# A change to a kernel

A Trainium2 kernel in Tile. Each change is traced through the code before it is run; then its result is given, and at the end why.

## The inputs

From the reference program:

~~~python
D_MODEL = 1024
BATCH = 1
SEQ = 256
DEPTH = 2
GRID_W = 64
NA_HEADS = 4
NA_HEAD_DIM = 64
NA_KH = 8
NA_KW = 16
NA_QB = 16
MLA_HEADS = 4
MLA_Q_LORA = 256
MLA_KV_LORA = 128
MLA_NOPE = 64
MLA_ROPE = 32
MLA_V = 64
GQA_HEADS = 8
GQA_KV_HEADS = 2
GQA_HEAD_DIM = 64
N_BRANCHES = 3
FFN_HIDDEN = -(-8 * D_MODEL // (3 * 256)) * 256
Q_BLOCK = 128
ROPE_THETA = 10000.0
AXIAL_THETA = 10000.0
NORM_EPS = 1e-6
N_MOD = 6
kernel_name = "hybrid_na_mla_gqa_encoder"
_drawn_inputs = setup_inputs
def setup_inputs(seed: int = 0) -> dict:
    key = jax.random.key(seed)
    ks = jax.random.split(key, 24)
    f32 = jnp.float32
    def w(k, shape, fan_in):
        return jax.random.normal(k, shape, f32) * fan_in ** -0.5
    def gain(k, shape):
        return 1.0 + 0.02 * jax.random.normal(k, shape, f32)
    L, D = DEPTH, D_MODEL
    return {
        "x": jax.random.normal(ks[0], (BATCH, SEQ, D), f32),
        "c": jax.random.normal(ks[1], (BATCH, D), f32),
        "ada_w": w(ks[2], (L, D, N_MOD * D), D),
        "ada_b": 0.02 * jax.random.normal(ks[3], (L, N_MOD * D), f32),
        "norm_mix_g": gain(ks[4], (L, D)),
        "norm_ffn_g": gain(ks[5], (L, D)),
        "w_in": w(ks[6], (L, D, _in_cols()), D),
        "na_rpb": 0.1 * jax.random.normal(ks[7], (L, NA_HEADS, 2 * NA_KH - 1, 2 * NA_KW - 1), f32),
        "mla_q_norm_g": gain(ks[8], (L, MLA_Q_LORA)),
        "mla_kv_norm_g": gain(ks[9], (L, MLA_KV_LORA)),
        "mla_w_uq": w(ks[10], (L, MLA_Q_LORA, MLA_HEADS * (MLA_NOPE + MLA_ROPE)), MLA_Q_LORA),
        "mla_w_ukv": w(ks[11], (L, MLA_KV_LORA, MLA_HEADS * (MLA_NOPE + MLA_V)), MLA_KV_LORA),
        "gqa_q_norm_g": gain(ks[12], (L, GQA_HEAD_DIM)),
        "gqa_k_norm_g": gain(ks[13], (L, GQA_HEAD_DIM)),
        "w_br_na": w(ks[14], (L, NA_HEADS * NA_HEAD_DIM, D), NA_HEADS * NA_HEAD_DIM),
        "w_br_mla": w(ks[15], (L, MLA_HEADS * MLA_V, D), MLA_HEADS * MLA_V),
        "w_br_gqa": w(ks[16], (L, GQA_HEADS * GQA_HEAD_DIM, D), GQA_HEADS * GQA_HEAD_DIM),
        "w_out": w(ks[17], (L, D, D), D),
        "ffn_w_gate_up": w(ks[18], (L, D, 2 * FFN_HIDDEN), D),
        "ffn_w_down": w(ks[19], (L, FFN_HIDDEN, D), FFN_HIDDEN),
        "final_norm_g": gain(ks[20], (D,)),
    }
def setup_inputs(seed=0):
    import zlib
    import numpy as np
    out = dict(_drawn_inputs(seed))
    spreads = {}
    factors = {'norm_mix_g': 6.47,
     'norm_ffn_g': 3.02,
     'na_rpb': 4.574,
     'mla_q_norm_g': 8.0,
     'mla_kv_norm_g': 8.0,
     'gqa_q_norm_g': 8.0,
     'gqa_k_norm_g': 8.0,
     'final_norm_g': 2.969}
    for name, (base, spread) in spreads.items():
        noise = np.random.default_rng([zlib.crc32(name.encode()), seed]).standard_normal(out[name].shape)
        drawn = base * np.exp(spread * noise) if base else spread * noise
        out[name] = __import__('jax').numpy.asarray(drawn.astype(out[name].dtype))
    for name, factor in factors.items():
        out[name] = (out[name] * factor).astype(out[name].dtype)
    return out
~~~

## The kernel

This version passes the check below.

~~~python
from contextlib import ExitStack
import numpy as np
import concourse.bass as bass
import concourse.tile as tile
from concourse import mybir
from concourse._compat import with_exitstack
F32 = mybir.dt.float32
F32R = mybir.dt.float32r
AF = mybir.ActivationFunctionType
ALU = mybir.AluOpType
AX = mybir.AxisListType
P = 128
L = 2
S = 256
D = 1024
NT = S // P
KC = D // P
W = 64
EPS = 1e-6
NEG = -3.0e38
FF = 2816
FFC = FF // P
LAG = 4
DEF = 5
@with_exitstack
def encoder_kernel(ctx: ExitStack, tc: tile.TileContext, x, consts, cols, rows, ada_b, rpb, ada_w, w_in,
                   w_uq, w_ukv, w_na, w_mla, w_gqa, w_out, w_gu, w_dn, fng, out):
    nc = tc.nc
    cpool = ctx.enter_context(tc.tile_pool(name="cpool", bufs=1))
    act = ctx.enter_context(tc.tile_pool(name="act", bufs=2))
    rawp = ctx.enter_context(tc.tile_pool(name="rawp", bufs=4))
    spl = ctx.enter_context(tc.tile_pool(name="spl", bufs=6))
    s4p = ctx.enter_context(tc.tile_pool(name="s4p", bufs=13))
    s2p = ctx.enter_context(tc.tile_pool(name="s2p", bufs=3))
    tmp = ctx.enter_context(tc.tile_pool(name="tmp", bufs=5))
    ppl = ctx.enter_context(tc.tile_pool(name="ppl", bufs=4))
    modp = ctx.enter_context(tc.tile_pool(name="modp", bufs=2))
    smp = ctx.enter_context(tc.tile_pool(name="smp", bufs=4))
    psmm = ctx.enter_context(tc.tile_pool(name="psmm", bufs=4, space=bass.MemoryType.PSUM))
    pstp = ctx.enter_context(tc.tile_pool(name="pstp", bufs=3, space=bass.MemoryType.PSUM))
    pso = ctx.enter_context(tc.tile_pool(name="pso", bufs=1, space=bass.MemoryType.PSUM))
    uid = [0]
    def nm(s):
        uid[0] += 1
        return f"{s}_{uid[0]}"
    def t4(shape, dtype=F32):
        return s4p.tile(shape, dtype, tag="s4", name=nm("s4"))
    def t2(shape, dtype=F32):
        return tmp.tile(shape, dtype, tag="tm", name=nm("tm"))
    def sm(n):
        return smp.tile([P, n], F32, tag=f"sm{n}", name=nm("sm"))
    def tpb():
        return pstp.tile([P, 512], F32, tag="tp", name=nm("tp"))
    x_sb = cpool.tile([P, NT, D], F32, name="x_sb")
    NCOL = cols.shape[1]
    cols_sb = cpool.tile([P, NCOL], F32, name="cols_sb")
    nc.sync.dma_start(cols_sb, cols)
    NCON = consts.shape[1]
    con = cpool.tile([P, NCON], F32, name="con")
    nc.sync.dma_start(con, consts)
    for t in range(NT):
        nc.sync.dma_start(x_sb[:, t, :], x[t * P:(t + 1) * P, :])
    o = 0
    axC = con[:, o:o + 128].rearrange("p (t d) -> p t d", t=NT); o += 128
    axS = con[:, o:o + 128].rearrange("p (t d) -> p t d", t=NT); o += 128
    mlC = con[:, o:o + 64].rearrange("p (t d) -> p t d", t=NT); o += 64
    mlS = con[:, o:o + 64].rearrange("p (t d) -> p t d", t=NT); o += 64
    mask = con[:, o:o + 64]; o += 64
    ident = con[:, o:o + P]; o += P
    ones = cpool.tile([P, P], F32, name="ones")
    nc.vector.memset(ones, 1.0)
    nhalf = cpool.tile([P, 8], F32, name="nhalf")
    nc.vector.memset(nhalf, -0.5)
    sc = cpool.tile([P, KC], F32, name="sc")
    nc.scalar.activation(sc, cols_sb[:, 0:KC], AF.Silu)
    def colp(l, kind, j0, n):
        base = KC + l * 64 + {"b": 0, "gm": 48, "gf": 56}[kind]
        return cols_sb[:, base + j0: base + j0 + n]
    def rstd_of(ms, n):
        r = sm(n)
        nc.gpsimd.tensor_tensor(out=r, in0=ms, in1=nhalf[:, 0:n], op=ALU.pow)
        return r
    mods = {}
    def col_mod(l, m, j0, n, acc):
        if (l, m) not in mods:
            mods[(l, m)] = modp.tile([P, KC], F32, tag=f"c{m}", name=nm("cm"))
        dst = mods[(l, m)][:, j0:j0 + n]
        ps = tpb()
        pv = ps.rearrange("p (j q) -> p j q", j=4)
        for j in range(n):
            nc.tensor.transpose(pv[:, j, :], acc[:, j * P:(j + 1) * P], ident)
        red = sm(4)[:, 0:n]
        nc.vector.tensor_reduce(out=red, in_=pv[:, 0:n, :], op=ALU.add, axis=AX.X)
        bcol = colp(l, "b", m * KC + j0, n)
        if m in (1, 4):
            r2 = sm(4)[:, 0:n]
            nc.vector.tensor_tensor(out=r2, in0=red, in1=bcol, op=ALU.add)
            g = colp(l, "gm" if m == 1 else "gf", j0, n)
            nc.vector.scalar_tensor_tensor(out=dst, in0=r2, scalar=1.0, in1=g, op0=ALU.add, op1=ALU.mult)
        else:
            nc.vector.tensor_tensor(out=dst, in0=red, in1=bcol, op=ALU.add)
    def ada_acc(acc, raw, kc0, nk):
        for j in range(nk):
            kc = kc0 + j
            if kc == 0:
                nc.vector.tensor_scalar_mul(acc, raw[:, j, :], sc[:, 0:1])
            else:
                nc.vector.scalar_tensor_tensor(out=acc, in0=raw[:, j, :], scalar=sc[:, kc:kc + 1], in1=acc,
                                               op0=ALU.mult, op1=ALU.add)
    def ada_quarter(l, m, q):
        c0 = m * D + q * 256
        raws = []
        for u in range(2):
            raw = t4([P, 4, 256])
            nc.sync.dma_start(raw, ada_w[l, u * 512:(u + 1) * 512, c0:c0 + 256].rearrange("(k p) n -> p k n", p=P))
            raws.append(raw)
        if m == 1:
            acc = modp.tile([P, 512], F32, tag="acc", name=nm("acc"))[:, 0:256]
            for u in range(2):
                ada_acc(acc, raws[u], 4 * u, 4)
            col_mod(l, m, q * 2, 2, acc)
        else:
            if (l, m) not in mods:
                mods[(l, m)] = modp.tile([P, KC], F32, tag=f"c{m}", name=nm("cm"))
            ps = tpb()
            for kc in range(KC):
                nc.tensor.matmul(ps[0:1, 0:256], sc[:, kc:kc + 1], raws[kc // 4][:, kc % 4, :], start=(kc == 0),
                                 stop=(kc == KC - 1))
            row = smp.tile([1, 256], F32, tag="row", name=nm("row"), bufs=1)
            nc.scalar.copy(row, ps[0:1, 0:256])
            pc = tpb()
            for j in range(2):
                nc.tensor.matmul(pc[:, j:j + 1], row[0:1, j * P:(j + 1) * P], ones[0:1, 0:1], start=True, stop=True)
            nc.vector.tensor_tensor(out=mods[(l, m)][:, q * 2:q * 2 + 2], in0=pc[:, 0:2],
                                    in1=colp(l, "b", m * KC + q * 2, 2), op=ALU.add)
    def ada_units(l, m, hf, row):
        st = {}
        def unit(u):
            def go():
                if u == 0:
                    st["acc"] = modp.tile([P, 512], F32, tag="acc", name=nm("acc"))
                raw = rawp.tile([P, 2, 512], F32, tag="raw", name=nm("raw"))
                c0 = m * D + hf * 512
                nc.sync.dma_start(raw, ada_w[l, u * 256:(u + 1) * 256, c0:c0 + 512].rearrange("(k p) n -> p k n", p=P))
                ada_acc(st["acc"], raw, 2 * u, 2)
                if u == 3:
                    fin()
            return go
        def fin():
            acc = st["acc"]
            if not row:
                col_mod(l, m, hf * 4, 4, acc)
                return
            if hf == 0:
                mods[(l, m)] = modp.tile([P, D], F32, tag="G", name=nm("G"))
            bb = t2([P, 512])
            c0 = m * D + hf * 512
            nc.sync.dma_start(bb, ada_b[l, c0:c0 + 512].partition_broadcast(P))
            ps = tpb()
            nc.tensor.matmul(ps, ones, acc, start=True, stop=True)
            nc.vector.tensor_tensor(out=mods[(l, m)][:, hf * 512:(hf + 1) * 512], in0=ps, in1=bb, op=ALU.add)
        return [unit(u) for u in range(4)]
    def act_tiles():
        return (act.tile([P, KC, S], F32R, tag="hi", name=nm("hi")),
                act.tile([P, KC, S], F32R, tag="lo", name=nm("lo")))
    def split_to(hi_ap, lo_ap, src):
        nc.scalar.copy(hi_ap, src)
        nc.vector.tensor_tensor(out=lo_ap, in0=src, in1=hi_ap.bitcast(F32), op=ALU.subtract)
    def sumsq(t, hf, ss):
        junk = t2([P, 512])
        nc.scalar.activation(junk, x_sb[:, t, hf * 512:(hf + 1) * 512], AF.Square, scale=1.0 / 32.0,
                             accum_out=ss[:, hf:hf + 1])
    def x_rstd(t, ss):
        ms = sm(1)
        nc.gpsimd.tensor_scalar(out=ms, in0=ss[:, 0:1], scalar1=ss[:, 1:2], scalar2=EPS, op0=ALU.add, op1=ALU.add)
        return rstd_of(ms, 1)
    def x_transposed(t, r, hf):
        xs = t2([P, 512])
        nc.vector.tensor_scalar_mul(xs, x_sb[:, t, hf * 512:(hf + 1) * 512], r)
        ps = tpb()
        pv = ps.rearrange("p (j q) -> p j q", j=4)
        for j in range(4):
            nc.tensor.transpose(pv[:, j, :], xs[:, j * P:(j + 1) * P], ident)
        return pv
    def modulate(t, kc0, n, xT, A, B, hT):
        full = t2([P, 512])
        fv = full.rearrange("p (j q) -> p j q", j=4)
        for j in range(n + 1):
            if j < n:
                kc = kc0 + j
                nc.scalar.activation(fv[:, j, :], xT[:, j, :], AF.Identity, scale=A[:, kc:kc + 1], bias=B[:, kc:kc + 1])
            if j >= 1:
                kc = kc0 + j - 1
                split_to(hT[0][:, kc, t * P:(t + 1) * P], hT[1][:, kc, t * P:(t + 1) * P], fv[:, j - 1, :])
    def norm_half(t, r, hf, A, B, hT):
        modulate(t, hf * 4, 4, x_transposed(t, r, hf), A, B, hT)
    items = []
    def add(srcs, nk, n, mm, post=None, pre=()):
        items.append(dict(srcs=srcs, nk=nk, n=n, mm=mm, post=post, pre=list(pre)))
        return items[-1]
    def load_split(it):
        nk, n = it["nk"], it["n"]
        raw = rawp.tile([P, 2, 512], F32, tag="raw", name=nm("raw"))
        c = 0
        for src in it["srcs"]:
            w = src.shape[1]
            nc.sync.dma_start(raw[:, 0:nk, c:c + w], src.rearrange("(k p) n -> p k n", p=P))
            c += w
        hi = spl.tile([P, 2, 512], F32R, tag="whi", name=nm("whi"))
        lo = spl.tile([P, 2, 512], F32R, tag="wlo", name=nm("wlo"))
        split_to(hi[:, 0:nk, 0:n], lo[:, 0:nk, 0:n], raw[:, 0:nk, 0:n])
        it["w"] = (hi, lo)
    def group(units_src, nkc, n, lhs, post, kc0=0, pres=None):
        ps = {}
        nu = (nkc + 1) // 2
        for u in range(nu):
            nk = min(2, nkc - 2 * u)
            def mm(t, it, u=u, nk=nk):
                if u == 0:
                    ps[t] = psmm.tile([P, 512], F32, tag="mm", name=nm("mm"))
                hi, lo = it["w"]
                for j in range(nk):
                    kc = 2 * u + j
                    first, last = kc == 0, kc == nkc - 1
                    nc.tensor.matmul(ps[t][:, 0:n], lhs(t, 0, kc), hi[:, j, 0:n], start=first, stop=False)
                    nc.tensor.matmul(ps[t][:, 0:n], lhs(t, 0, kc), lo[:, j, 0:n], start=False, stop=False)
                    nc.tensor.matmul(ps[t][:, 0:n], lhs(t, 1, kc), hi[:, j, 0:n], start=False, stop=last)
            pf = None
            if u == nu - 1:
                pf = lambda t: post(t, ps[t])
            add(units_src(u), nk, n, mm, pf)
    def lhs_of(T, off=0):
        return lambda t, part, kc: T[part][:, off + kc, t * P:(t + 1) * P]
    def kslice(w2d, c0, n):
        return lambda u: [w2d[u * 256:(u + 1) * 256, c0:c0 + n]]
    side = {}
    flush = set()
    cur = [0]
    deferred = []
    def later(k, fn):
        deferred.append((cur[0] + k, fn))
    def run_due(now):
        due = [f for d, f in deferred if d <= now]
        deferred[:] = [(d, f) for d, f in deferred if d > now]
        for f in due:
            f()
    def at(i, fn):
        side.setdefault(i, []).append(fn)
    ssn = {}
    def new_ss(key):
        ssn[key] = {t: smp.tile([P, 2], F32, tag="ss", name=nm("ss")) for t in range(NT)}
        return ssn[key]
    state = {}
    def layer(l):
        st = state.setdefault(l, {})
        if "hT" not in st:
            st["hT"] = None
        i0 = len(items)
        def params():
            rw = cpool.tile([P, 512], F32, tag="rw", name=nm("rw"))
            nc.sync.dma_start(rw, rows[l].partition_broadcast(P))
            st["rw"] = rw
            for nme, g0 in (("q", 384), ("k", 448)):
                gC = cpool.tile([P, NT, 64], F32, tag=f"gC{nme}", name=nm("gC"))
                gS = cpool.tile([P, NT, 64], F32, tag=f"gS{nme}", name=nm("gS"))
                g = rw[:, g0:g0 + 64]
                nc.gpsimd.tensor_tensor(out=gC, in0=axC, in1=g.unsqueeze(1).to_broadcast([P, NT, 64]), op=ALU.mult)
                gSv = gS.rearrange("p t (a b i) -> p t a b i", a=2, b=2)
                axv = axS.rearrange("p t (a b i) -> p t a b i", a=2, b=2)
                gv = g.rearrange("p (a b i) -> p a b i", a=2, b=2)
                for t in range(NT):
                    for b in range(2):
                        nc.gpsimd.tensor_tensor(out=gSv[:, t, :, b, :], in0=axv[:, t, :, b, :], in1=gv[:, :, 1 - b, :],
                                                op=ALU.mult)
                st["gC" + nme], st["gS" + nme] = gC, gS
            st["ml_s"] = smp.tile([P, NT, 2], F32, tag="mls", name=nm("mls"))
            st["kpe"] = cpool.tile([P, NT, 32], F32, tag="kpe", name=nm("kpe"))
            st["rq"] = cpool.tile([P, NT, 8], F32, tag="rq", name=nm("rq"))
        def na_bias():
            st["bias"] = []
            for t in range(NT):
                hk = t4([P, 16, W])
                for r in range(2):
                    base = rpb[l, 2 * t + r]
                    src = bass.AP(tensor=base.tensor, offset=base.offset, ap=[[1, W], [127, 16], [1, W]])
                    nc.sync.dma_start(hk[r * W:(r + 1) * W], src)
                b = t4([P, 16, W])
                rev = bass.AP(tensor=hk.tensor, offset=hk.offset + W - 1, ap=[list(hk.ap[0]), [W, 16], [-1, W]])
                nc.gpsimd.tensor_tensor(out=b, in0=rev, in1=mask.unsqueeze(1).to_broadcast([P, 16, W]), op=ALU.add)
                st["bias"].append(b)
        def lazy(key, shape):
            if key not in st:
                st[key] = t4(shape)
            return st[key]
        win = w_in[l]
        def post_g1(t, ps):
            c = t2([P, 416])
            nc.scalar.copy(c, ps[:, 0:416])
            junk = t2([P, 512])
            s = sm(2)
            nc.scalar.activation(junk[:, 0:256], c[:, 0:256], AF.Square, scale=1.0 / 16.0, accum_out=s[:, 0:1])
            nc.scalar.activation(junk[:, 256:384], c[:, 256:384], AF.Square, scale=float(128.0 ** -0.5),
                                 accum_out=s[:, 1:2])
            ms = sm(2)
            nc.vector.tensor_scalar_add(ms, s, EPS)
            r = rstd_of(ms, 2)
            rw = st["rw"]
            cn = t2([P, 384])
            nc.vector.scalar_tensor_tensor(out=cn[:, 0:256], in0=c[:, 0:256], scalar=r[:, 0:1], in1=rw[:, 0:256],
                                           op0=ALU.mult, op1=ALU.mult)
            nc.vector.scalar_tensor_tensor(out=cn[:, 256:384], in0=c[:, 256:384], scalar=r[:, 1:2], in1=rw[:, 256:384],
                                           op0=ALU.mult, op1=ALU.mult)
            def b_():
                tpt = tpb()
                tv = tpt.rearrange("p (j q) -> p j q", j=4)
                for j in range(3):
                    nc.tensor.transpose(tv[:, j, :], cn[:, j * P:(j + 1) * P], ident)
                cT = t4([P, 2, 3, P], F32R)
                st.setdefault("cT", {})[t] = cT
                split_to(cT[:, 0], cT[:, 1], tv[:, 0:3, :])
            later(DEF, b_)
            kr = c[:, 384:416]
            kpe = st["kpe"][:, t, :]
            a = sm(32)
            nc.gpsimd.tensor_tensor(out=a, in0=kr, in1=mlC[:, t, :], op=ALU.mult)
            b = sm(32)
            for h in range(2):
                nc.gpsimd.tensor_tensor(out=b[:, h * 16:(h + 1) * 16], in0=kr[:, (1 - h) * 16:(2 - h) * 16],
                                        in1=mlS[:, t, h * 16:(h + 1) * 16], op=ALU.mult)
            nc.gpsimd.tensor_tensor(out=kpe, in0=a, in1=b, op=ALU.add)
        def post_ga(t, ps):
            q = t2([P, 512])
            nc.scalar.copy(q, ps)
            def b_():
                tpt = tpb()
                tv = tpt.rearrange("p (j q) -> p j q", j=4)
                for j in range(4):
                    nc.tensor.transpose(tv[:, j, :], q[:, j * P:(j + 1) * P], ident)
                nc.scalar.copy(lazy("qkT", [P, 4, S])[:, :, t * P:(t + 1) * P], tv)
            later(DEF, b_)
        def rope64(dst, tmpv, xin, C, Sg, H):
            xv = xin.rearrange("p (h d) -> p h d", h=H)
            nc.vector.tensor_tensor(out=dst.rearrange("p (h d) -> p h d", h=H), in0=xv,
                                    in1=C.unsqueeze(1).to_broadcast([P, H, 64]), op=ALU.mult)
            x5 = xin.rearrange("p (h a b i) -> p h a b i", h=H, a=2, b=2)
            t5 = tmpv.rearrange("p (h a b i) -> p h a b i", h=H, a=2, b=2)
            s4 = Sg.rearrange("p (a b i) -> p a b i", a=2, b=2)
            for b in range(2):
                nc.vector.tensor_tensor(out=t5[:, :, :, b, :], in0=x5[:, :, :, 1 - b, :],
                                        in1=s4[:, :, b, :].unsqueeze(1).to_broadcast([P, H, 2, 16]), op=ALU.mult)
            nc.vector.tensor_tensor(out=dst, in0=dst, in1=tmpv, op=ALU.add)
        def post_gc(t, ps):
            g = lazy("gcv", [P, NT, 512])[:, t, :]
            nc.scalar.copy(g, ps)
            k = g[:, 256:384]
            junk = t2([P, 512])
            nc.scalar.activation(junk[:, 0:128], k, AF.Square, scale=0.125)
            ssk = sm(2)
            nc.vector.tensor_reduce(out=ssk, in_=junk[:, 0:128].rearrange("p (h d) -> p h d", h=2), op=ALU.add, axis=AX.X)
            ms = sm(2)
            nc.vector.tensor_scalar_add(ms, ssk, EPS)
            r = rstd_of(ms, 2)
            rt = t2([P, 512])
            rope64(rt[:, 0:128], rt[:, 128:256], k, st["gCk"][:, t, :], st["gSk"][:, t, :], 2)
            kd = rt[:, 256:512].rearrange("p (h u d) -> p h u d", h=2, u=2)
            for u in range(2):
                nc.vector.tensor_tensor(out=kd[:, :, u, :], in0=rt[:, 0:128].rearrange("p (h d) -> p h d", h=2),
                                        in1=r.unsqueeze(2).to_broadcast([P, 2, 64]), op=ALU.mult)
            def b_():
                tpt = tpb()
                tv = tpt.rearrange("p (j q) -> p j q", j=4)
                for j in range(2):
                    nc.tensor.transpose(tv[:, j, :], rt[:, 256 + j * P:256 + (j + 1) * P], ident)
                if t == 0:
                    st["kcT"] = s2p.tile([P, 2, S], F32, tag="s2", name=nm("kcT"))
                nc.scalar.copy(st["kcT"][:, :, t * P:(t + 1) * P], tv[:, 0:2, :])
            later(DEF, b_)
        def post_gd(t, ps):
            q = t2([P, 512])
            nc.scalar.copy(q, ps)
            a = t2([P, 512])
            nc.scalar.activation(a, q, AF.Square, scale=0.125)
            ssq = sm(8)
            nc.vector.tensor_reduce(out=ssq, in_=a.rearrange("p (h d) -> p h d", h=8), op=ALU.add, axis=AX.X)
            ms = sm(8)
            nc.vector.tensor_scalar_add(ms, ssq, EPS)
            r = rstd_of(ms, 8)
            nc.gpsimd.tensor_scalar_mul(st["rq"][:, t, :], r, 0.125)
            rt = t2([P, 512])
            rope64(rt, a, q, st["gCq"][:, t, :], st["gSq"][:, t, :], 8)
            def b_():
                tpt = tpb()
                tv = tpt.rearrange("p (j q) -> p j q", j=4)
                for j in range(4):
                    nc.tensor.transpose(tv[:, j, :], rt[:, j * P:(j + 1) * P], ident)
                nc.scalar.copy(lazy("qcT", [P, 4, S])[:, :, t * P:(t + 1) * P], tv)
            later(DEF, b_)
        def heads_T(src, dst, t):
            tpt = tpb()
            tv = tpt.rearrange("p (j q) -> p j q", j=4)
            for h in range(4):
                nc.tensor.transpose(tv[0:96, h, :], src[:, h * 96:(h + 1) * 96], ident)
            nc.scalar.copy(dst[0:96, :, t * P:(t + 1) * P], tv[0:96, :, :])
        def post_uq(t, ps):
            q = t2([P, 384])
            nc.scalar.copy(q, ps[:, 0:384])
            qv = q.rearrange("p (h d) -> p h d", h=4)
            pe = qv[:, :, 64:96]
            a = t2([P, 2, 4, 32])
            nc.vector.tensor_tensor(out=a[:, 0], in0=pe, in1=mlC[:, t, :].unsqueeze(1).to_broadcast([P, 4, 32]),
                                    op=ALU.mult)
            for b in range(2):
                nc.vector.tensor_tensor(out=a[:, 1, :, b * 16:(b + 1) * 16], in0=pe[:, :, (1 - b) * 16:(2 - b) * 16],
                                        in1=mlS[:, t, b * 16:(b + 1) * 16].unsqueeze(1).to_broadcast([P, 4, 16]),
                                        op=ALU.mult)
            nc.vector.tensor_tensor(out=pe, in0=a[:, 0], in1=a[:, 1], op=ALU.add)
            later(DEF, lambda: heads_T(q, lazy("qmT", [P, 4, S]), t))
        def post_ukv(t, ps):
            pv = ps.rearrange("p (h u d) -> p h u d", h=4, u=2)
            if t == 0:
                st["vb"] = s2p.tile([P, NT, 256], F32, tag="s2", name=nm("vb"))
            k = t2([P, 384])
            kv = k.rearrange("p (h d) -> p h d", h=4)
            nc.scalar.copy(st["vb"][:, t, :].rearrange("p (h d) -> p h d", h=4), pv[:, :, 1, :])
            nc.scalar.copy(kv[:, :, 0:64], pv[:, :, 0, :])
            nc.vector.tensor_copy(kv[:, :, 64:96], st["kpe"][:, t, :].unsqueeze(1).to_broadcast([P, 4, 32]))
            later(DEF, lambda: heads_T(k, lazy("kmT", [P, 4, S]), t))
        hlhs = lambda t, part, kc: st["hT"][part][:, kc, t * P:(t + 1) * P]
        clhs = lambda off: (lambda t, part, kc: st["cT"][t][:, part, off + kc, :])
        group(kslice(win, 768, 416), 8, 416, hlhs, post_g1)
        group(kslice(win, 0, 512), 8, 512, hlhs, post_ga)
        iGC = len(items)
        group(lambda u: [win[u * 256:(u + 1) * 256, 512:768], win[u * 256:(u + 1) * 256, 1696:1952]], 8, 512, hlhs,
              post_gc)
        if l == 0:
            a, b = items[i0:i0 + 4], items[i0 + 4:i0 + 8]
            items[i0:i0 + 8] = [v for ab in zip(a, b) for v in ab]
        group(lambda u: [w_uq[l]], 2, 384, clhs(0), post_uq)
        group(lambda u: [w_ukv[l]], 1, 512, clhs(2), post_ukv)
        iGD = len(items)
        group(kslice(win, 1184, 512), 8, 512, hlhs, post_gd)
        iG = len(items)
        st["gate"] = {}
        def post_gate(gi):
            def f(t, ps):
                if t == 0:
                    st["gate"][gi] = t4([P, NT, 512])
                nc.scalar.activation(st["gate"][gi][:, t, :], ps, AF.Tanh, scale=0.5)
            return f
        for gi in range(6):
            group(kslice(win, 1952 + gi * 512, 512), 8, 512, hlhs, post_gate(gi))
        iB = len(items)
        def attn_head(branch, h):
            d = {}
            hs = h % 4
            def s1():
                if branch == "na":
                    r0 = (h % 2) * 64
                    rows_ = slice(r0, r0 + 64)
                    q = lambda t: st["qkT"][rows_, h // 2, t * P:(t + 1) * P]
                    k = st["qkT"][rows_, 2 + h // 2, :]
                elif branch == "mla":
                    q = lambda t: st["qmT"][0:96, h, t * P:(t + 1) * P]
                    k = st["kmT"][0:96, h, :]
                else:
                    r0 = (h % 2) * 64
                    rows_ = slice(r0, r0 + 64)
                    q = lambda t: st["qcT"][rows_, h // 2, t * P:(t + 1) * P]
                    k = st["kcT"][rows_, h // 4, :]
                sp = tpb()
                sv = sp.rearrange("p (t k) -> p t k", t=NT)
                for t in range(NT):
                    nc.tensor.matmul(sv[:, t, :], q(t), k, start=True, stop=True)
                pt = ppl.tile([P, NT, S], F32, tag="pp", name=nm("P"))
                src = sv
                if branch == "na":
                    for t in range(NT):
                        nc.vector.scalar_tensor_tensor(
                            out=pt[:, t, :], in0=sv[:, t, :], scalar=0.125,
                            in1=st["bias"][t].rearrange("p (h r) c -> p h (r c)", h=4)[:, h, :],
                            op0=ALU.mult, op1=ALU.add)
                    src = pt
                mx = sm(2)
                nc.vector.tensor_reduce(out=mx, in_=src, op=ALU.max, axis=AX.X, negate=True)
                scale = [1.0, 1.0]
                nb = mx
                if branch == "mla":
                    scale = [float(96.0 ** -0.5)] * 2
                    nb = sm(2)
                    nc.vector.tensor_scalar_mul(nb, mx, scale[0])
                elif branch == "gqa":
                    scale = [st["rq"][:, t, h:h + 1] for t in range(NT)]
                    nb = sm(2)
                    nc.vector.tensor_tensor(out=nb, in0=mx, in1=st["rq"][:, :, h], op=ALU.mult)
                if hs == 0:
                    st["rs"] = smp.tile([P, NT, 4], F32, tag="rs", name=nm("rs"))
                d["rs"] = st["rs"]
                for t in range(NT):
                    nc.scalar.activation(pt[:, t, :], src[:, t, :], AF.Exp, bias=nb[:, t:t + 1], scale=scale[t],
                                         accum_out=d["rs"][:, t, hs:hs + 1])
                d["pt"] = pt
            def s2():
                tp_ = tpb()
                tv = tp_.rearrange("p (k q) -> p k q", k=NT)
                for k in range(NT):
                    for t in range(NT):
                        nc.tensor.transpose(tv[:, k, t * P:(t + 1) * P], d["pt"][:, t, k * P:(k + 1) * P], ident)
                ptT = ppl.tile([P, NT, S], F32, tag="pp", name=nm("PT"))
                if h % 2 == 0:
                    nc.vector.tensor_copy(ptT, tv)
                else:
                    nc.scalar.copy(ptT, tv)
                if hs == 0:
                    st["o"] = pso.tile([P, 512], F32, tag="o", name=nm("o"))
                ov = st["o"].rearrange("p (t h d) -> p t h d", t=NT, h=4)
                for t in range(NT):
                    for k in range(NT):
                        if branch == "na":
                            v = st["gcv"][:, k, h * 64:(h + 1) * 64]
                        elif branch == "mla":
                            v = st["vb"][:, k, h * 64:(h + 1) * 64]
                        else:
                            v = st["gcv"][:, k, 384 + (h // 4) * 64:384 + (h // 4 + 1) * 64]
                        nc.tensor.matmul(ov[:, t, hs, :], ptT[:, k, t * P:(t + 1) * P], v, start=(k == 0),
                                         stop=(k == NT - 1))
                if hs == 3:
                    rc = smp.tile([P, NT, 4], F32, tag="rc", name=nm("rc"))
                    nc.vector.reciprocal(rc, d["rs"])
                    on = t2([P, 512])
                    nv = on.rearrange("p (t h d) -> p t h d", t=NT, h=4)
                    nc.vector.tensor_tensor(out=nv, in0=ov, in1=rc.unsqueeze(3).to_broadcast([P, NT, 4, 64]), op=ALU.mult)
                    if st.get("oT") is None:
                        st["oT"] = act_tiles()
                    tp2 = tpb()
                    t2v = tp2.rearrange("p (j q) -> p j q", j=2)
                    for j in range(2):
                        for t in range(NT):
                            nc.tensor.transpose(t2v[:, j, t * P:(t + 1) * P],
                                                on[:, t * 256 + j * P:t * 256 + (j + 1) * P], ident)
                    c0 = {"na": 0, "mla": 2, "gqa": 4 + 2 * (h // 4)}[branch]
                    split_to(st["oT"][0][:, c0:c0 + 2, :], st["oT"][1][:, c0:c0 + 2, :], t2v)
            return s1, s2
        tasks = [attn_head("na", h) for h in range(4)] + [attn_head("mla", h) for h in range(4)] \
            + [attn_head("gqa", h) for h in range(8)]
        s = iG
        span = (iB - 2) - s
        seq = []
        for i in range(len(tasks) + 1):
            if i < len(tasks):
                seq.append(tasks[i][0])
            if i >= 1:
                seq.append(tasks[i - 1][1])
        for i, f in enumerate(seq):
            at(s + (i * span) // len(seq), f)
        flush.add(i0)
        at(i0, params)
        at(i0 + 8, na_bias)
        st["m"] = {}
        def post_br(bi, cg):
            def f(t, ps):
                g = st["gate"][bi * 2 + cg][:, t, :]
                if bi == 0:
                    m = t2([P, 512])
                    st["m"][t] = m
                    nc.vector.scalar_tensor_tensor(out=m, in0=g, scalar=1.0, in1=ps, op0=ALU.add, op1=ALU.mult)
                    return
                m = st["m"][t]
                y = t2([P, 512])
                nc.vector.scalar_tensor_tensor(out=y, in0=g, scalar=1.0, in1=ps, op0=ALU.add, op1=ALU.mult)
                nc.gpsimd.tensor_tensor(out=m, in0=m, in1=y, op=ALU.add)
                if bi == 2:
                    if st.get("mT") is None:
                        st["mT"] = act_tiles()
                    tpt = tpb()
                    tv = tpt.rearrange("p (j q) -> p j q", j=4)
                    for j in range(4):
                        nc.tensor.transpose(tv[:, j, :], m[:, j * P:(j + 1) * P], ident)
                    hi = st["mT"][0][:, cg * 4:cg * 4 + 4, t * P:(t + 1) * P]
                    lo = st["mT"][1][:, cg * 4:cg * 4 + 4, t * P:(t + 1) * P]
                    nc.scalar.mul(hi, tv, 0.5)
                    nc.vector.scalar_tensor_tensor(out=lo, in0=tv, scalar=0.5, in1=hi.bitcast(F32), op0=ALU.mult,
                                                   op1=ALU.subtract)
            return f
        olhs = lambda off: (lambda t, part, kc: st["oT"][part][:, off + kc, t * P:(t + 1) * P])
        for cg in range(2):
            for bi, (wt, nk, off) in enumerate(((w_na[l], 2, 0), (w_mla[l], 2, 2), (w_gqa[l], 4, 4))):
                group(kslice(wt, cg * 512, 512), nk, 512, olhs(off), post_br(bi, cg))
        iO = len(items)
        flush.add(iO)
        def post_res(key, m, after):
            def f_(cg):
                def f(t, ps):
                    G = mods[(l, m)][:, cg * 512:(cg + 1) * 512]
                    xa = x_sb[:, t, cg * 512:(cg + 1) * 512]
                    y = t2([P, 512])
                    nc.vector.tensor_tensor(out=y, in0=ps, in1=G, op=ALU.mult)
                    nc.vector.tensor_tensor(out=xa, in0=xa, in1=y, op=ALU.add)
                    if key not in ssn:
                        new_ss(key)
                    sumsq(t, cg, ssn[key][t])
                    if cg == 1:
                        after(t)
                return f
            return f_
        def after_mix(t):
            r = x_rstd(t, ssn[(l, "f")][t])
            if t == 0:
                st["h2T"] = act_tiles()
            for hf in range(2):
                norm_half(t, r, hf, mods[(l, 4)], mods[(l, 3)], st["h2T"])
        mlhs = lambda t, part, kc: st["mT"][part][:, kc, t * P:(t + 1) * P]
        pr = post_res((l, "f"), 2, after_mix)
        for cg in range(2):
            group(kslice(w_out[l], cg * 512, 512), 8, 512, mlhs, pr(cg))
        iF = len(items)
        flush.add(iF)
        st["hid"] = {}
        st["sg"] = {}
        flhs = lambda t, part, kc: st["h2T"][part][:, kc, t * P:(t + 1) * P]
        def hid_out(gi, n, t, sgv, up):
            hd = t2([P, 512])
            nc.vector.tensor_tensor(out=hd[:, 0:n], in0=sgv, in1=up, op=ALU.mult)
            nj = n // P
            def b_():
                tpt = tpb()
                tv = tpt.rearrange("p (j q) -> p j q", j=4)
                for j in range(nj):
                    nc.tensor.transpose(tv[:, j, :], hd[:, j * P:(j + 1) * P], ident)
                ht = t4([P, 2, 4, P], F32R)
                st["hid"][(gi, t)] = ht
                split_to(ht[:, 0, 0:nj], ht[:, 1, 0:nj], tv[:, 0:nj])
            later(DEF, b_)
        def post_gt(gi):
            def f(t, ps):
                sg = t2([P, 512])
                nc.scalar.activation(sg, ps, AF.Silu)
                st["sg"][(gi, t)] = sg
            return f
        def post_up(gi):
            return lambda t, ps: hid_out(gi, 512, t, st["sg"][(gi, t)], ps)
        def post_last(t, ps):
            sg = t2([P, 512])
            nc.scalar.activation(sg[:, 0:256], ps[:, 0:256], AF.Silu)
            hid_out(5, 256, t, sg[:, 0:256], ps[:, 256:512])
        wg = w_gu[l]
        for gi in range(5):
            group(kslice(wg, gi * 512, 512), 8, 512, flhs, post_gt(gi))
            group(kslice(wg, FF + gi * 512, 512), 8, 512, flhs, post_up(gi))
        group(lambda u: [wg[u * 256:(u + 1) * 256, 2560:2816], wg[u * 256:(u + 1) * 256, FF + 2560:FF + 2816]], 8, 512,
              flhs, post_last)
        iD = len(items)
        def after_ffn(t):
            if l + 1 < L:
                s_ = state.setdefault(l + 1, {"hT": None})
                r = x_rstd(t, ssn[(l, "n")][t])
                if t == 0:
                    s_["hT"] = act_tiles()
                for hf in range(2):
                    norm_half(t, r, hf, mods[(l + 1, 1)], mods[(l + 1, 0)], s_["hT"])
            else:
                r = x_rstd(t, ssn[(l, "n")][t])
                for hf in range(2):
                    y = t2([P, 512])
                    nc.vector.scalar_tensor_tensor(out=y, in0=x_sb[:, t, hf * 512:(hf + 1) * 512], scalar=r,
                                                   in1=state["fng"][:, hf * 512:(hf + 1) * 512], op0=ALU.mult,
                                                   op1=ALU.mult)
                    nc.sync.dma_start(out[t * P:(t + 1) * P, hf * 512:(hf + 1) * 512], y)
        dlhs = lambda t, part, kc: st["hid"][(kc // 4, t)][:, part, kc % 4, :]
        pr2 = post_res((l, "n"), 5, after_ffn)
        for cg in range(2):
            group(kslice(w_dn[l], cg * 512, 512), FFC, 512, dlhs, pr2(cg))
        iE = len(items)
        def spread(units, a, b):
            n = len(units)
            for i, f in enumerate(units):
                at(a + (i * (b - a)) // n, f)
        spread([f for m, row in ((2, True), (4, False), (3, False)) for hf in range(2) for f in ada_units(l, m, hf, row)],
               i0 + 12, iB - 6)
        un = [f for hf in range(2) for f in ada_units(l, 5, hf, True)]
        if l + 1 < L:
            un += [f for m in (1, 0) for hf in range(2) for f in ada_units(l + 1, m, hf, False)]
        else:
            def load_fng():
                f = modp.tile([P, D], F32, tag="G", name="fng_sb")
                nc.sync.dma_start(f, fng.partition_broadcast(P))
                state["fng"] = f
            at(iF + 30, load_fng)
        spread(un, iF + 10, iD)
    state[0] = {"hT": None}
    ss0 = new_ss((0, "m"))
    for l in range(L):
        layer(l)
    xT0 = {}
    def first_a():
        for t in range(NT):
            for hf in range(2):
                sumsq(t, hf, ss0[t])
            r = x_rstd(t, ss0[t])
            for hf in range(2):
                xT0[(t, hf)] = ppl.tile([P, 4, P], F32, tag="pp", name=nm("xT"))
                nc.scalar.copy(xT0[(t, hf)], x_transposed(t, r, hf))
        state[0]["hT"] = act_tiles()
    def first_q(q):
        for m in (1, 0):
            ada_quarter(0, m, q)
        for t in range(NT):
            modulate(t, 2 * q, 2, xT0[(t, q // 2)][:, (q % 2) * 2:(q % 2) * 2 + 2, :], mods[(0, 1)], mods[(0, 0)], state[0]["hT"])
    def run_mm(t, i):
        it = items[i]
        it["mm"](t, it)
        if it["post"]:
            it["post"](t)
    pend = []
    for i, it in enumerate(items):
        cur[0] = i
        if i in flush:
            while pend:
                run_mm(1, pend.pop(0))
            run_due(len(items))
        run_due(i)
        if i == 0:
            first_a()
            first_q(0)
        if i < 6 and i % 2 == 0:
            first_q(i // 2 + 1)
        for f in side.get(i, ()):
            f()
        load_split(it)
        if len(pend) >= LAG:
            run_mm(1, pend.pop(0))
        run_mm(0, i)
        pend.append(i)
        if i < 8:
            run_mm(1, pend.pop(0))
    while pend:
        run_mm(1, pend.pop(0))
def _tables():
    f = np.float32
    t = np.arange(S)
    pos_t, pos_r, pos_c = t.astype(f), (t // W).astype(f), (t % W).astype(f)
    def cs(pos):
        half = 16
        inv = f(1.0) / (f(10000.0) ** (np.arange(half, dtype=f) / f(half)))
        ang = (pos[:, None] * inv[None, :]).astype(f)
        c, s = np.cos(ang).astype(f), np.sin(ang).astype(f)
        return np.concatenate([c, c], 1), np.concatenate([-s, s], 1)
    rC, rS = cs(pos_r)
    cC, cS = cs(pos_c)
    mC, mS = cs(pos_t)
    axC, axS = np.concatenate([rC, cC], 1), np.concatenate([rS, cS], 1)
    def tok(a):
        return a.reshape(NT, P, -1).transpose(1, 0, 2).reshape(P, -1)
    q = np.arange(P) % W
    ws = np.clip(q - 8, 0, W - 16)
    kc = np.arange(W)
    valid = (kc[None, :] >= ws[:, None]) & (kc[None, :] < ws[:, None] + 16)
    mask = np.where(valid, 0.0, NEG).astype(f)
    return np.ascontiguousarray(np.concatenate([tok(axC), tok(axS), tok(mC), tok(mS), mask, np.eye(P, dtype=f)], 1),
                                dtype=f)
def _layout(inputs):
    a = {k: np.ascontiguousarray(v) for k, v in inputs.items()}
    def col(v):
        return v.reshape(-1, P).T
    cols = np.concatenate([col(a["c"].reshape(D))] + [
        np.concatenate([col(a["ada_b"][l]), col(a["norm_mix_g"][l]), col(a["norm_ffn_g"][l])], 1) for l in range(L)], 1)
    rows = np.concatenate([a["mla_q_norm_g"], a["mla_kv_norm_g"], a["gqa_q_norm_g"], a["gqa_k_norm_g"]], 1)
    rp = np.zeros((L, 4, 15, 127), np.float32)
    rp[..., 48:79] = a["na_rpb"]
    rp = rp[..., ::-1]
    rp = np.stack([rp[:, :, 7 - r:11 - r] for r in range(4)], 1).reshape(L, 4, 16, 127)
    return [
        ("x", a["x"].reshape(S, D)), ("consts", _tables()), ("cols", cols), ("rows", rows), ("ada_b", a["ada_b"]),
        ("rpb", rp), ("ada_w", a["ada_w"]), ("w_in", a["w_in"]), ("w_uq", a["mla_w_uq"]), ("w_ukv", a["mla_w_ukv"]),
        ("w_na", a["w_br_na"]), ("w_mla", a["w_br_mla"]), ("w_gqa", a["w_br_gqa"]), ("w_out", a["w_out"]),
        ("w_gu", a["ffn_w_gate_up"]), ("w_dn", a["ffn_w_down"]), ("fng", a["final_norm_g"]),
    ]
def kernel(**inputs):
    import concourse.bacc as _bacc
    from concourse.bass_utils import run_bass_kernel_spmd as _run
    nc = _bacc.Bacc("TRN2", target_bir_lowering=False, num_devices=1)
    arrays, args = {}, []
    for name, arr in _layout(inputs):
        arr = np.ascontiguousarray(arr)
        arrays[f"in_{name}_dram"] = arr
        args.append(nc.dram_tensor(f"in_{name}_dram", arr.shape, mybir.dt.from_np(arr.dtype), kind="ExternalInput").ap())
    args.append(nc.dram_tensor("out_0_dram", (S, D), F32, kind="ExternalOutput").ap())
    with tile.TileContext(nc) as tc:
        encoder_kernel(tc, *args)
    r = _run(nc, [arrays], core_ids=[0])
    return r.results[0]["out_0_dram"].reshape(1, S, D)
~~~

## The check

Each version is built for the chip and then run in the instruction-level simulator with its race detector on. The run must end, and the outputs must be finite and agree with the reference within bounds. A version can fail by a data race, a semaphore race, a deadlock, NaN or inf, wrong values, a read of memory that it has not written, or a refusal by the build. The simulator fills memory that was never written with NaN and refuses most reads of bytes that still belong to an earlier tile. Tile gives a tile its slot at its first write; tiles of one tag take their slots in the order in which the code first writes them, while other ready work may be reordered; a deadlock over slots is found when the kernel is built.

## Change 1, to the kernel above

~~~diff
--- before.py
+++ after.py
@@ -20,7 +20,7 @@
 NEG = -3.0e38
 FF = 2816
 FFC = FF // P
-LAG = 4
+LAG = 5
 DEF = 5
 @with_exitstack
 def encoder_kernel(ctx: ExitStack, tc: tile.TileContext, x, consts, cols, rows, ada_b, rpb, ada_w, w_in,
~~~

### Trace

1. The diff has one hunk: `LAG = 4` becomes `LAG = 5`. It changes how far `run_mm(1, ...)` trails `run_mm(0, i)` in the item loop. Touched are the life of `whi`/`wlo` (tag slots 6 each), the `mm` PSUM tiles (4), and every token-tile-1 `post`, including its `later(DEF, ...)` part. No shape or index changes.

2. Weights: does the longer lag outrun six slots? At item i, `load_split(it)` comes before `run_mm(1, pend.pop(0))`, so items i-5 to i are held, which is six. Item i-6 had its last read at item i-1, emitted earlier. Exactly six fit.

3. PSUM: `ps[t]` is first written at u == 0 and read by `post(t, ps[t])` right after the group's last matmul. One t=0 tile and one t=1 tile are open at once, against `bufs=4`. Closed.

4. Item numbers in layer 0 (i0 = 0): g1 and ga fill 0-7 interleaved, gc 8-11, uq 12, ukv 13, gd 14-17, so iG = 18. Six gate groups of 4 give iB = 42 and span = 40 - 18 = 22. With `if i < 8` the queue is drained at once. Item 8 is then queued, and items 8-12 fill `pend` to 5. Item 13 pops 8, and generally item i pops i-5.

5. Temporaries: does tag `tm` (5 slots) block for ever? At item 17, held are k of ukv t=0 (13 to 18), rt of gc t=1 (16 to 21), q of uq t=1 (17 to 22), plus q, a and rt of `post_gd`: six. The sixth needs the k tile freed by `heads_T` at item 18, and that work needs nothing of the new rt, so it may be reordered ahead. With lag 4 the count was also six (gc from 15, uq from 16). No cycle is shown.

6. Consumers that need both token tiles: attention task order is s1_0, s1_1, s2_0, s1_2, s2_1, s1_3, s2_2, s1_4, placed by `at(s + (i * span) // len(seq), f)` with 32 entries.
 - NA s1_0 at 18 reads `qkT`. In layer 1 its t=1 half has post at 12 and is due at 17; in layer 0 it is due at 12. Closed.
 - `gcv` t=1 is written at 16; the first s2 is at 19. Closed.
 - s1_4 (first MLA head) has index 7: 18 + 154 // 32 = 22.
 - `qmT` t=1: uq item 12 runs t=1 at 17, due 22. `run_due(i)` precedes `for f in side.get(i, ())`, so it just arrives.

7. `kmT` t=1: ukv item 13 runs t=1 at 18, and `later(DEF, lambda: heads_T(k, lazy("kmT", [P, 4, S]), t))` makes it due at 23. Does s1_4 need it? Its key is `k = st["kmT"][0:96, h, :]`, all 256 columns, read by `nc.tensor.matmul(sv[:, t, :], q(t), k, start=True, stop=True)` at item 22. Only columns 0-127 exist then, from the t=0 call due at 18. Columns 128-255 are written at item 23. With lag 4 the call was due at 22, ahead of the side work, so it had no slack.

8. Could dependency tracking repair the order? The read is traced before the write, so the write must wait for the read. The read gains no earlier producer.

9. What lies in those bytes? `kmT` uses tag `s4` with 13 slots. Four `ada_quarter` calls for each of m=1 and m=0 allocate 2 raw tiles each, 16 in all, before it, so every slot has been used. The unwritten half therefore holds bytes of an earlier tile, which the simulator refuses rather than returning NaN.

10. Remaining places: `kcT` t=1 is due at 21 and `qcT` t=1 at 27; the first GQA s1_8 (index 15) is at 28. `vb` t=1 is at 18, its first use at 24. `cT[1]` is due at 11 in layer 0 and 13 in layer 1, read at 17. `hid[(5, 1)]` is due at iD+9, read at iD+15. At branch ends, `flush` drains `pend`. All close.

11. The forecast is a read at item 22 of the second half of `kmT`, before its write at item 23, on every schedule. It comes in layer 0, before any output could show a number. A slot deadlock is the lesser possibility and none was found, so the first failure expected is the stale read.

Verdict before the run: it reads memory that it has not written, or goes out of bounds (chance of passing: 3 in 100).

### Result

The version read memory that it had not written, or went out of bounds.

~~~text
RuntimeError: Attempt to read data for sbuf tensor s4_218_896 (id: 195) accessed memory that's potentially conflicting with
  - s4_90_422 (line 47, id: 83)
~~~

## Trying a fix

Steps 7 and 9 found this: the message names the tile read, likely `kmT`, as s4_218_896 (id 195), and s4_90_422 (id 83) as the earlier owner of conflicting bytes. `post_ukv` must supply token tile 1 one item sooner; its own delay is the narrowest place.

~~~diff
--- before.py
+++ after.py
@@ -425,5 +425,5 @@
             nc.scalar.copy(kv[:, :, 0:64], pv[:, :, 0, :])
             nc.vector.tensor_copy(kv[:, :, 64:96], st["kpe"][:, t, :].unsqueeze(1).to_broadcast([P, 4, 32]))
-            later(DEF, lambda: heads_T(k, lazy("kmT", [P, 4, S]), t))
+            later(DEF - 1, lambda: heads_T(k, lazy("kmT", [P, 4, S]), t))
         hlhs = lambda t, part, kc: st["hT"][part][:, kc, t * P:(t + 1) * P]
         clhs = lambda off: (lambda t, part, kc: st["cT"][t][:, part, off + kc, :])
~~~

The second half of `kmT` becomes due at 18 + 4 = 22, and `run_due(i)` precedes the side work holding `s1_4`; layer 1 has the same offsets. The first half comes at 17, still after `qmT`, so the `s4` order stays. Its `k` tile is freed before `post_gd`, bringing the `tm` count at item 17 to five. The other consumers keep their margins. A slot cycle under the longer lag is the remaining risk, and looks small. Chance of passing: 90 in 100.

The patched version passed the check.

The run confirms that the program builds without a slot deadlock and passes with `LAG = 5`; it was not run on a chip. The patch cures the fault: the full write of `kmT` is now traced before its first full read. It gives up one item of distance before the key transposes, for both token tiles and layers, and leaves no spare item. Placing the first MLA `s1` later would be another mend.

## Why change 1 failed

The deciding rule, from the check's description, is that the simulator refuses most reads of bytes that still belong to an earlier tile, this score matmul's read of `kmT` among them. Before the change, `LAG = 4` made the second `heads_T` of `kmT` due at item 22, where `run_due(i)` precedes the side work.

A chip would be harmed too (not run): the score matmul would take stale `ada_w` values as keys, and the later write could not help it.

The trace in hindsight. Step 7 decided it, helped by steps 8 and 9. Numbering the `nm` names in order gives `s4_218` to `kmT` and `s4_90`, thirteen `s4` tiles earlier, to a raw `ada_w` tile; only the first MLA score matmul reads `kmT` this early.

Step 1 is false in "every token-tile-1 `post`": items 0 to 7 run theirs at once under either lag, and a `flush` item drains the rest of `pend` under either lag.

Step 3 is false in "One t=0 tile and one t=1 tile are open at once": layer 0 interleaves g1 and ga in items 0 to 7, so four `mm` tiles are open, exactly `bufs=4`.

Step 5 is false in "With lag 4 the count was also six": at lag 4 item 17 also pops ukv's t=1, which adds its k tile, making seven. Its six for lag 5 recounts correctly.

The failing run already settled that lag 5 brings no slot deadlock at build time, since it reached the read. The patched version shows further that no other consumer fails the check at lag 5, as steps 6 and 10 had it.

To carry over. When a lag or deferral constant in a software pipeline changes, recompute for each deferred write the item where it falls due and compare it with the item of the first read that covers any of the bytes it writes, including the order of deferred and side work inside one item.
